# A change to a kernel

A Trainium2 kernel in raw Bass. Each change is traced through the code before it is run; then its result is given, and at the end why.

## The inputs

From the reference program:

~~~python
D_MODEL = 1024
BATCH = 1
SEQ = 128
DEPTH = 4
DEC_BATCH = 1
DEC_SEQ = 512
PAST_LEN = 128
GRID_W = 64
N_MIXERS = 4
HEAD_DIM = 64
N_HEADS = D_MODEL // HEAD_DIM
N_KV = N_HEADS // 4
GQA_GROUP = N_HEADS // N_KV
DIFF_HEADS = D_MODEL // (2 * HEAD_DIM)
POOL_WINDOWS = (2, 4, 8, 16)
POOL_GROUPS = len(POOL_WINDOWS)
POOL_CH = D_MODEL // POOL_GROUPS
WINDOW = 128
Q_BLOCK = 128
D_FF = ((8 * D_MODEL // 3 + 127) // 128) * 128
CONV_W = 3
ROPE_THETA = 10000.0
EPS = 1e-6
NEG = -1e30
N_POOL = (DEPTH + 3) // 4
N_GQA = (DEPTH + 2) // 4
N_DIFF = (DEPTH + 1) // 4
N_WIN = DEPTH // 4
kernel_name = "hybrid_dit_prefix_ctx_step"
F32 = jnp.float32
~~~

The reference program's inputs, by name, type and shape:

~~~text
x_prompt: float32 [1, 128, 1024]
x_sample: float32 [1, 512, 1024]
cache_gqa_k: float32 [1, 1, 128, 4, 64]
cache_gqa_v: float32 [1, 1, 128, 4, 64]
cache_diff_k: float32 [1, 1, 128, 8, 2, 64]
cache_diff_v: float32 [1, 1, 128, 8, 128]
cache_win_k: float32 [1, 1, 128, 4, 64]
cache_win_v: float32 [1, 1, 128, 4, 64]
c: float32 [1, 1024]
c_ctx: float32 [1024]
norm1_g: float32 [4, 1024]
norm2_g: float32 [4, 1024]
w_mod: float32 [4, 1024, 6144]
b_mod: float32 [4, 6144]
ffn_w_in: float32 [4, 1024, 5632]
ffn_conv_w: float32 [4, 3, 5632]
ffn_conv_b: float32 [4, 5632]
ffn_w_out: float32 [4, 2816, 1024]
pool_w: float32 [1, 4, 256, 256]
pool_scale: float32 [1, 1024]
gqa_w_qkv: float32 [1, 1024, 1536]
gqa_q_norm: float32 [1, 64]
gqa_k_norm: float32 [1, 64]
gqa_w_o: float32 [1, 1024, 1024]
diff_w_qkv: float32 [1, 1024, 3072]
diff_q_norm: float32 [1, 64]
diff_k_norm: float32 [1, 64]
diff_lambda_q1: float32 [1, 64]
diff_lambda_k1: float32 [1, 64]
diff_lambda_q2: float32 [1, 64]
diff_lambda_k2: float32 [1, 64]
diff_sub_norm: float32 [1, 128]
diff_w_o: float32 [1, 1024, 1024]
win_w_qkv: float32 [1, 1024, 1536]
win_q_norm: float32 [1, 64]
win_k_norm: float32 [1, 64]
win_sink: float32 [1, 16]
win_w_o: float32 [1, 1024, 1024]
~~~

## The kernel

This version passes the check below. Parts that the changes do not touch are left out, as marked.

~~~python
import math
from contextlib import ExitStack
import numpy as np
import concourse.bass as bass
from concourse import mybir
F32 = mybir.dt.float32
F32R = mybir.dt.float32r
ALU = mybir.AluOpType
ACT = mybir.ActivationFunctionType
AX_X = mybir.AxisListType.X
ds = bass.ds
P = 128
D_MODEL = 1024
SEQ = 128
DEC_SEQ = 512
PAST = 128
DEPTH = 4
# ... lines 18 to 21 left out
GROUP = HEADS // KV_HEADS
# ... lines 23 to 29 left out
KT = D_MODEL // P
# ... lines 31 to 33 left out
TOK = SEQ + DEC_SEQ
HALF = TOK // 2
BANK = 512
UNITS = 8
UNIT = 512
FF_TILES = D_FF // P
ITERS = FF_TILES // 2
MOD_PASSES = 12
# ... lines 42 to 48 left out
FIRST_CHUNK = [sum(MIX_CHUNKS[:l]) + ITERS * l for l in range(DEPTH)]
FFN_CHUNK = [FIRST_CHUNK[l] + MIX_CHUNKS[l] for l in range(DEPTH)]
N_CHUNKS = FFN_CHUNK[-1] + ITERS
V_BMOD, V_N1, V_N2, V_CONV = 0, 48, 56, 64
V_LAYER = V_CONV + ITERS * 4 * 4
V_POOL = DEPTH * V_LAYER
# ... lines 55 to 80 left out
def program(nc, t):
    with ExitStack() as ctx:
# ... lines 83 to 90 left out
        def sem(name):
            return ctx.enter_context(nc.semaphore(name))
# ... lines 93 to 158 left out
        KQ_CACHE, KQ_KC, KQ_QC, KQ_Q = 4, 5, 6, 7
# ... lines 160 to 200 left out
        psA = ctx.enter_context(nc.psum_tensor("psA", [P, 4, BANK], F32))
        psB = ctx.enter_context(nc.psum_tensor("psB", [P, 4, BANK], F32))
# ... lines 203 to 227 left out
        s_mrows = sem("mod_rows_copied")
# ... lines 229 to 240 left out
        s_u = sems("u_evacuated", DEPTH)
        s_conv = sems("conv_done", DEPTH)
        s_silu = sems("silu_done", DEPTH)
        s_gate = sems("gate_done", DEPTH)
        s_ghi = sems("g_hi_ready", DEPTH)
        s_g = sems("g_ready", DEPTH)
        s_o = sems("ffn_out_computed", DEPTH)
        s_oadd = sems("ffn_out_added", DEPTH)
        s_mx = {0: sem("pool_out_computed")}
        s_mxadd = sems("mix_out_added", DEPTH)
# ... lines 251 to 316 left out
        UNIT_AT = {(("c", h) if j == 0 else (h, j)): u for u, (h, j) in enumerate(UNITS_G)}
        SLOTS = range(-1, len(UNITS_G) + 9)
        KEY_PREP, QCTX_PREP, QUERY_PREP, PV_CTX, PV_PARTS = {}, {}, {}, {}, {}
        for g in range(KV_HEADS):
            first = UNIT_AT[GROUP * g, 1]
            QCTX_PREP[first - 1] = g
            QUERY_PREP[first + 2] = 2 * g + 1
            PV_CTX[UNIT_AT["c", g] + 4] = g
            if g < KV_HEADS - 1:
                QUERY_PREP[first + 10] = 2 * g + 2
                KEY_PREP[first + 12], KEY_PREP[first + 14] = (g + 1, 0), (g + 1, 1)
# ... lines 328 to 330 left out
        def g_uses():
# ... lines 332 to 349 left out
            table, last = {}, {}
            for i, (key, bank, who) in enumerate(order):
                table[key] = (i, bank, last.get(bank), who, *counts[key])
                last[bank] = key
# ... lines 354 to 366 left out
        def g_bank(*key):
            bank = G_USES[key][1]
            if key[0] == "pc":
                return psA[:, bank - 4, 3 * P - P // 2:4 * P - P // 2]
# ... lines 371 to 390 left out
        def g_scores(l, u):
            j = UNITS_G[u][1]
            if l == 1 and j:
                half = (NT * P) // 2
                return psA[:, 2 * (u % 2):2 * (u % 2) + 2, 0:half], lambda b: b[:, :].rearrange("p (a n) -> p a n", a=2)
            n = n_probs(l, j)
            return psA[:, 2 * (u % 2), 0:n], lambda b: b[:, 0:n]
# ... lines 398 to 412 left out
        D_BC = {NT * h + 14: ("l", h) for h in range(DIFF_HEADS - 1)}
        D_BC[30], D_BC[45], D_BC[47] = ("c", 0), ("c", 1), ("l", DIFF_HEADS - 1)
        last = max(D_BC)
        D_PROJ = {last - 2: range(0, 2), last - 1: range(2, 4), last: range(4, KT - 1), last + 1: range(KT - 1, KT)}
# ... lines 417 to 436 left out
        def d_uses():
# ... lines 438 to 451 left out
            table, last, n = {}, {}, {"a": 0, "d": 0}
            for i, (key, bank, who) in enumerate(order):
                table[key] = (i, bank, last.get(bank), who)
                last[bank] = key
# ... lines 456 to 490 left out
        def attention_pe(pe, l):
# ... lines 492 to 520 left out
            def scores(u):
# ... lines 522 to 526 left out
                ps = psA[:, 2 * (u % 2):2 * (u % 2) + 2, :].rearrange("p a n -> p (a n)")
# ... lines 528 to 636 left out
        def attention_diff_pe(pe, l, proj_first):
# ... lines 638 to 650 left out
            def scores(u):
# ... lines 652 to 658 left out
                for m in range(2):
                    if u:
                        pe.wait_ge(s_e[l], 2 * u - 1 + m)
                    for i, k0, n in parts:
                        r = slice(m * DH, (m + 1) * DH)
                        ins = pe.matmul(psA[:, 2 * m + i, 0:n], x[r, q0:q0 + P], x[r, k0:k0 + n], start=True, stop=True)
# ... lines 665 to 683 left out
            def mixed(s):
                d_free(pe, "mix", s)
                for part in D_MIX[s]:
# ... lines 687 to 691 left out
                    elif part[0] == "c":
# ... lines 693 to 728 left out
            for s in SLOTS_D:
                if s in (0, 1):
                    keep_on(pe, (5, 9)[s], OUT_LAT)
                elif s % NT == 1 and s + 1 < len(UNITS_D):
# ... lines 733 to 838 left out
        def attention_diff_act(act, own, l, split_first):
            def exp(u):
                h, j = UNITS_D[u]
                for m in range(2):
# ... lines 843 to 846 left out
                    if j:
                        src = psA[:, 2 * m:2 * m + 2, 0:(NT * P) // 2]
                        dst = probs_d[u % 3][m][:, :].rearrange("p (a n) -> p a n", a=2)
                    else:
                        src, dst = psA[:, 2 * m, 0:P], probs_d[u % 3][m][:, 0:P]
# ... lines 852 to 896 left out
        X_BANKS = [(psA, 0), (psA, 2), (psB, 0), (psA, 0), (psA, 2)]
# ... lines 898 to 911 left out
        def pool_pe(pe, product, mod_raw, mod_raw_sum):
# ... lines 913 to 929 left out
            def average_x(d):
# ... lines 931 to 934 left out
                average(lambda j: y_tok[:, j, d * P:(d + 1) * P], d // 2, psA[:, d % 2, :], s_my)
            def average_ctx(half):
                if half:
                    pe.wait_ge(s_minx, half)
                for d in range(4 * half, 4 * half + 4):
                    ins = pe.matmul(psA[:, 2, d % 4 * P:(d % 4 + 1) * P], y_tok[:, 0, d * P:(d + 1) * P],
                                    band_ctx(d // 2), start=True, stop=True)
                ins.then_inc(s_myx, 1)
            def mix(d, out, cols):
                g, n = d // 2, slice(d % 2 * P, (d % 2 + 1) * P)
                for k in range(2):
# ... lines 946 to 948 left out
                    if k == 0:
                        first = ins
                return first, ins
            def mix_lat(d):
# ... lines 953 to 956 left out
                first, ins = mix(d, psB[:, 2 + d % 2, :], (SEQ, TOK))
                if d % 4 == 2:
                    first.then_inc(s_wused, 2)
# ... lines 960 to 963 left out
            def mix_ctx(half):
# ... lines 965 to 969 left out
                for d in range(4 * half, 4 * half + 4):
                    ins = mix(d, psA[:, 3, d % 4 * P:(d % 4 + 1) * P], (0, SEQ))[1]
# ... lines 972 to 1087 left out
        def pool_dve(dve, own, lo_w, mod_raw_copy, mod_raw_bias):
# ... lines 1089 to 1153 left out
            def modulated(d):
# ... lines 1155 to 1159 left out
                dve.scalar_tensor_tensor(out=mixed_in[d % 2][:, :], in0=psA[:, d % 2, :], scalar=mod_a[:, d, 1:2],
                                         in1=shifted[d % 2][:, :], op0=ALU.mult, op1=ALU.add).then_inc(s_min, 1)
            def modulated_ctx(half):
# ... lines 1163 to 1167 left out
                for i in range(4):
                    ins = dve.scalar_tensor_tensor(out=mixed_ctx[:, i, :], in0=psA[:, 2, i * P:(i + 1) * P],
# ... lines 1170 to 1198 left out
            def add_mixed_ctx(half):
                dve.wait_ge(s_mxx, half + 1)
                for i in range(4):
                    d = 4 * half + i
                    x = xT[:, d, CTX0:CTX0 + SEQ]
                    ins = dve.scalar_tensor_tensor(out=x, in0=psA[:, 3, i * P:(i + 1) * P], scalar=pool_gate[:, d, 0:1],
# ... lines 1205 to 1466 left out
        def attention_diff_dve(dve, own, l, lo_first):
# ... lines 1468 to 1481 left out
            def take(kind, h):
# ... lines 1483 to 1485 left out
                first, n = {"k0": (0, 4), "k1": (KQ_CACHE, 3), "q": (KQ_Q, 4)}[kind]
                dve.tensor_copy(kq[h % 2][:, first:first + n, :].rearrange("p a n -> p (a n)"),
                                d_bank(kind, h)[:, 0:n * P]).then_inc(s_td[l], 1)
            def maximum(u, m):
                dve.wait_ge(s_s[l], 2 * u + m + 1)
                i = u % 3
                if UNITS_D[u][1]:
                    own(dve.tensor_reduce(top[i][:, m:m + 1], psA[:, 2 * m:2 * m + 2, 0:(NT * P) // 2],
                                          mybir.AxisListType.XY, ALU.max))
                else:
                    own(dve.tensor_reduce(top[i][:, m:m + 1], psA[:, 2 * m, 0:P], AX_X, ALU.max))
# ... lines 1497 to 1513 left out
            def take_mixed(s):
# ... lines 1515 to 1517 left out
                for n, part in enumerate(parts):
# ... lines 1519 to 1521 left out
                    elif part[0] == "c":
# ... lines 1523 to 1577 left out
        def _(sp):
# ... lines 1579 to 1608 left out
            for i in range(2, MOD_PASSES):
# ... lines 1610 to 1614 left out
            for l in range(DEPTH):
# ... lines 1616 to 1622 left out
                else:
                    nq = QKV_CHUNKS[l]
                    kv = qkv[nq]
                    sp.wait_ge(s_o[l - 1], KT * ITERS)
# ... lines 1627 to 1655 left out
                    load_wo(ITERS * l)
                    if l < DEPTH - 1:
                        load_m(MOD_PASSES * (l + 1), 0)
# ... lines 1659 to 1661 left out
                if l == 0:
                    sp.wait_ge(s_mraw, 2 * MOD_PASSES)
                    load_m(MOD_PASSES, 0)
                cf = FFN_CHUNK[l]
                def ffn_loads(it, last):
                    load_w(it + (cf + 2), 0)
                    if not last:
                        sp.wait_ge(s_wolo, it * 2 + (2 * ITERS * l + 2))
                        load_wo(it + (ITERS * l + 1))
                    if l < DEPTH - 1:
                        sp.wait_ge(s_mraw, it * 2 + 2 * (MOD_PASSES * (l + 1) + 1))
                        load_m(it + (MOD_PASSES * (l + 1) + 1), 0)
                    load_w(it + (cf + 2), 1)
                ffn_loads(0, False)
                with sp.Fori(1, ITERS - 2) as it:
                    ffn_loads(it, False)
                ffn_loads(ITERS - 2, False)
                ffn_loads(ITERS - 1, True)
            for d in range(KT):
                sp.wait_ge(s_oadd[DEPTH - 1], KT * (ITERS - 1) + d + 1)
                sp.dma_start(t["yT"][:, d * COLS:(d + 1) * COLS], xT[:, d, :]).then_inc(s_y, 16)
            sp.wait_ge(s_y, 16 * KT)
            sp.wait_ge(s_kv_out, 32 * (DEPTH - 1))
        @block.gpsimd
        def _(pool):
# ... lines 1687 to 1699 left out
            for l in range(DEPTH):
# ... lines 1701 to 1735 left out
        def _(pe):
            def product(outs, w, x, first, last):
                for n, (wp, xp) in enumerate(((w[0], x[0]), (w[0], x[1]), (w[1], x[0]))):
                    for o, (a, b) in outs:
                        ins = pe.matmul(o, wp, xp[:, a:b], start=first and n == 0, stop=last and n == 2)
# ... lines 1741 to 1743 left out
            def mod_half(pair, g, loads, outs):
                pe.wait_ge(s_m[pair][g], loads * 16)
                n = 2 * P // len(outs)
                for c, out in enumerate(outs):
                    for k in range(KT):
                        q = slice(32 * (k % 4), 32 * (k % 4 + 1))
                        ins = pe.matmul(out[q, :], cond[:, k, :], m_stage[pair][:, g, k, c * n:(c + 1) * n],
                                        start=(k < 4), stop=(k >= 4))
                ins.then_inc(s_mraw, 1)
            def mod_sum(rows, outs):
                pe.wait_ge(s_mrows, rows)
# ... lines 1755 to 1757 left out
            def mod_raw(i):
                if i >= 2:
                    pe.wait_ge(s_modok, i - 1)
                for g in range(2):
                    mod_half(i % 2, g, i // 2 + 1, [psB[:, 1 - i % 2, 2 * P * g:2 * P * (g + 1)]])
            def mod_raw_sum(i):
                mod_sum(i + 1, [psB[:, 1 - i % 2, c * P:(c + 1) * P] for c in range(4)])
            def mod_ffn(l, it, g):
                mod_half(0, g, it + (6 + MOD_PASSES * l + 1),
                         beside(g))
            def mod_ffn_sum(l, it):
                mod_sum(it * 2 + (MOD_PASSES * (2 * l + 1) + 2), beside(0) + beside(1))
            def mod_gap(l, it):
                for g in range(2):
                    mod_half(0, g, it + (6 + MOD_PASSES * l + 1),
                             [psA[:, 2 * g + c, 3 * P:4 * P] for c in range(2)])
            def mod_gap_sum(l, it, outs=None):
                mod_sum(it * 2 + (MOD_PASSES * (2 * l + 1) + 2), outs or [psA[:, c, 3 * P:] for c in range(4)])
            def norm_pe(n, gap=None):
                if gap is not None:
                    mod_gap(*gap)
                if n > 1:
                    keep_on(pe, (11 if n % 2 else 5) if gap is not None else 20, psA[:, 0, :])
                if n == 1:
                    pe.wait_ge(s_modok, MOD_PASSES - 2)
# ... lines 1783 to 1812 left out
            for l in range(DEPTH):
                c0 = FIRST_CHUNK[l]
                if l:
                    norm_pe(2 * l, (l - 1, MOD_PASSES - 1))
# ... lines 1817 to 1819 left out
                else:
                    def qkv_hi(i, k):
                        o, col = psA[:, i % 4, :], i % NT * P
# ... lines 1823 to 1825 left out
                    def qkv_lo(i, k):
                        o, col = psA[:, i % 4, :], i % NT * P
# ... lines 1828 to 1831 left out
                        for i in range(4):
                            qkv_hi(i, k)
                        pe.wait_ge(s_h, KT * (2 * l - 1) + k + 1)
                        for i in range(4):
                            ins = qkv_lo(i, k)
                            if k == KT - 1:
                                ins.then_inc(s_qp[l], 1)
                    for c in range(QKV_CHUNKS[l]):
                        for j in range(NT):
                            i = c * NT + j
                            if i < 4:
                                continue
                            pe.wait_ge(s_qe[l], i - 3)
                            for k in range(KT):
                                if j == 0:
                                    pe.wait_ge(s_wlo, UNITS * (c0 + c) + k + 1)
                                qkv_hi(i, k)
                                ins = qkv_lo(i, k)
                                if j == NT - 1 and k < KT - 1:
                                    ins.then_inc(s_wused, 1)
                            if j < NT - 1:
                                ins.then_inc(s_qp[l], 1)
                            else:
                                ins.then_inc(s_wused, 1)
                    cp = c0 + QKV_CHUNKS[l]
                    def proj_first(ks):
                        proj_tiles(l, cp, 0, (h_hi, h_lo, halves(psA if l == 2 else psB, 0)), ks, ATT_READY[l])
                    if l == 2:
                        attention_diff_pe(pe, l, proj_first)
                    else:
                        attention_pe(pe, l)
                        proj_first(range(KT))
                    for dt in range(1, KT):
                        if dt >= 2:
                            pe.wait_ge(s_mxadd[l], dt - 1)
                        proj_tiles(l, cp + dt // 4, dt, (h_hi, h_lo, halves(psB, dt % 2)))
                norm_pe(2 * l + 1, (l, 0) if 1 <= l < DEPTH - 1 else None)
                cf = FFN_CHUNK[l]
                def u_tile(it, ft, first):
                    if not (first and ft < 2):
                        pe.wait_ge(s_u[l], it * 4 + (ft - 1))
                    proj_tiles(l, it + cf, ft, (h_hi, h_lo, halves(psA, ft % 2)))
                def first_u_tiles():
                    if l == 0:
                        mod_raw_sum(10)
                    for k in range(KT):
                        if k % 4 == 0:
                            pe.wait_ge(s_wlo, UNITS * cf + k // 4 + 3)
                        if l == 0 and k == 3:
                            mod_raw(11)
                        if l == 0 and k == 5:
                            mod_raw_sum(11)
                        pe.wait_ge(s_hhi, KT * 2 * l + k + 1)
                        for ft in range(2):
                            u, c = 2 * ft + k // 4, (k % 4) * P
                            for n, w in enumerate((w_hi, w_lo)):
                                for o, (a, b) in halves(psA, ft):
                                    pe.matmul(o, w[:, u, c:c + P], h_hi[:, k, a:b], start=(k == 0 and n == 0), stop=False)
                        pe.wait_ge(s_h, KT * 2 * l + k + 1)
                        for ft in range(2):
                            u, c = 2 * ft + k // 4, (k % 4) * P
                            for o, (a, b) in halves(psA, ft):
                                ins = pe.matmul(o, w_hi[:, u, c:c + P], h_lo[:, k, a:b], start=False, stop=(k == KT - 1))
                            if ft == 0 and k in (3, 7):
                                ins.then_inc(s_wused, 1)
                    ins.then_inc(s_wused, 2)
                def out_pass(it, last=False):
                    gh, gl = (g_hi_last, g_lo_last) if last else (g_hi, g_lo)
                    pe.wait_ge(s_g[l], it * 2 + 2)
                    if not last:
                        pe.wait_ge(s_wolo, it * 2 + (2 * ITERS * l + 2))
                    for d in range(KT):
                        if last and d % (KT // 2) == 0:
                            pe.wait_ge(s_wolo, it * 2 + (2 * ITERS * l + 1 + d // (KT // 2)))
                        if last and l < DEPTH - 1:
                            if d == 3:
                                mod_gap_sum(l, it)
                            if d == KT - 1:
                                pe.wait_ge(s_modok, it + (MOD_PASSES * (l + 1) + 1))
                        if d == 0 and l < DEPTH - 1 and not last:
# ... lines 1912 to 1924 stand in the diff
                                          (gh[:, f, :], gl[:, f, :]), f == 0, f == 1)
                        ins.then_inc(s_o[l], 1)
                def ffn_iter(it, first):
                    if first:
                        first_u_tiles()
                    else:
                        u_tile(it, 0, first)
                        u_tile(it, 1, first)
                    if not first:
                        out_pass(it - 1)
                    elif l == 0:
# ... lines 1936 to 1943 stand in the diff
                        mod_ffn_sum(l, 0)
                ffn_iter(0, True)
                ffn_iter(1, False)
                with pe.Fori(2, ITERS - 1) as it:
                    ffn_iter(it, False)
                for ft in range(4):
                    u_tile(ITERS - 1, ft, False)
                out_pass(ITERS - 2)
                out_pass(ITERS - 1, True)
        @block.scalar
        def _(act):
            own = Steps(act, s_act)
            def split_w(c, units, waits=None):
                for u in units:
                    if waits is not None:
                        act.wait_ge(s_wused, waits + u + 1)
                    act.wait_ge(s_w[u // 4], c * 16 + 16)
                    act.activation(w_hi[:, u, :], w_stage[:, u, :], ACT.Copy).then_inc(s_whi, 1)
            def square(n, d):
                l, second = n // 2, n % 2
                m = n - 1
                if n == 1:
                    act.wait_ge(s_mxxadd, d // 4 + 1)
                if second:
                    act.wait_ge(s_mxadd[l], d + 1)
                    if d == 0 and l:
                        act.wait_ge(s_kv_out, 32 * l)
                else:
                    act.wait_ge(s_oadd[l - 1], KT * (ITERS - 1) + d + 1)
                if d >= 3:
                    act.wait_ge(s_sqsum, (KT - 2) * m + d - 2)
                dst = sq_sum if d == 0 else sq[d % 2]
                act.activation(dst[:, :], xT[:, d, :], ACT.Square).then_inc(s_sq, 1)
            def norm_act(n):
                l, second = n // 2, n % 2
                for d in range(0 if not second else KT - 1 if l else KT, KT):
                    square(n, d)
                b = MOD_SH2 if second else MOD_SH1
                for d in range(KT):
                    act.wait_ge(s_xs, KT * (n - 1) + d + 1)
                    for i, (o, c, w) in enumerate(((0, CTX0, SEQ), (SEQ, LAT0, DEC_SEQ))):
                        ins = act.activation(h_hi[:, d, o:o + w], xs[d % 2][:, c:c + w], ACT.Identity,
                                             bias=mod[l % 2][:, b + d, i:i + 1])
                        if i == 0:
                            own(ins)
                    ins.then_inc(s_hhi, 1)
            act.wait_ge(s_small, 32)
            act.wait_ge(s_pool, 2)
            act.activation(cond[:, :, 0:2], vec[:, V_COND:V_SUM].rearrange("p (k i) -> p k i", i=2),
                           ACT.Silu).then_inc(s_cond, 1)
            for l in range(DEPTH):
                if l:
                    norm_act(2 * l)
                c0 = FIRST_CHUNK[l]
                if l == 0:
                    pool_act(act, own, split_w, square)
                else:
                    nq = QKV_CHUNKS[l]
                    kv = qkv[nq]
                    normed = {(c, j): (i, n) for i, (c, j, n) in enumerate(NORMED[l])}
                    for c in range(nq):
                        for j in range(NT):
                            i = c * NT + j
                            between = {2: range(0, 4), 3: range(4, 6), 4: range(6, UNITS)} if c == 0 else {4: range(UNITS)}
                            if c < nq - 1:
                                split_w(c0 + c + 1, between.get(j, ()), waits=UNITS * (c0 + c))
                            if j < NT - 1:
                                act.wait_ge(s_qp[l], c * (NT - 1) + j + 1)
                            else:
                                act.wait_ge(s_wused, UNITS * (c0 + c + 1))
                            ps = psA[:, i % 4, :]
                            if (c, j) in normed:
                                k, n = normed[c, j]
                                if k >= 2:
                                    act.wait_ge(s_qms[l], k - 1)
                                own(act.activation(qkv_sq[k % 2][:, 0:n * DH], ps[:, 0:n * DH], ACT.Square))
                            act.activation(kv[:, j, c * UNIT:(c + 1) * UNIT], ps, ACT.Copy).then_inc(s_qe[l], 1)
                    act.wait_ge(s_qkv, l)
                    cw = c0 + nq
                    (attention_diff_act if l == 2 else attention_act)(act, own, l, lambda units: split_w(cw, units))
# ... lines 2024 to 2031 left out
                def evac(it, ft, first):
                    act.wait_ge(s_wused, it * UNITS + (UNITS * cf + 2 * ft + 2))
                    if not (first and ft < 2):
                        act.wait_ge(s_conv[l], it * 4 + (ft - 1))
                    ctx, lat = tokens(psA, ft % 2)
                    act.activation(u_raw[ft % 2][:, CTX0:CTX0 + SEQ], ctx, ACT.Copy)
                    act.activation(u_raw[ft % 2][:, LAT0:LAT0 + DEC_SEQ], lat, ACT.Copy).then_inc(s_u[l], 1)
# ... lines 2039 to 2048 left out
                def ffn_iter(it, first, last):
                    for p in range(2):
                        evac(it, 2 * p, first)
                        if not last:
                            split_next(it, 2 * p)
                        evac(it, 2 * p + 1, first)
                        if not last:
                            split_next(it, 2 * p + 1)
                        silu(it, p)
                        if p == 0:
                            if not first:
                                act.wait_ge(s_o[l], it * KT)
                            act.wait_ge(s_wo, it * 16 + 16 * (ITERS * l + 1))
# ... lines 2062 to 2064 left out
                def ffn_last(it):
                    for ft in range(4):
# ... lines 2067 to 2069 left out
                        if l < DEPTH - 1:
# ... lines 2071 to 2074 left out
                    act.wait_ge(s_wo, it * 16 + 16 * (ITERS * l + 1))
# ... lines 2076 to 2083 left out
                with act.Fori(2, ITERS - 1) as it:
                    ffn_iter(it, False, False)
                ffn_last(ITERS - 1)
        @block.vector
        def _(dve):
# ... lines 2089 to 2110 left out
            def mod_raw_copy(i):
# ... lines 2112 to 2114 left out
                dve.tensor_copy(mod_rows[:, :, :].rearrange("p a n -> p (a n)"), psB[:, 1 - i % 2, :]).then_inc(s_mrows, 1)
            def mod_raw_bias(i):
                mod_bias(0, FIRST_ORDER[i], psB[:, 1 - i % 2, :].rearrange("p (i q j) -> p i j q", i=4, q=4)[:, :, 0:2, :], i + 1)
            def mod_copy_ffn(l, it, g, ps=psB):
                dve.wait_ge(s_mraw, it * 2 + (2 * MOD_PASSES * (l + 1) + g + 1))
                dve.wait_ge(s_mod, it + MOD_PASSES * (l + 1))
                dve.tensor_copy(mod_rows[:, 2 * g:2 * g + 2, :],
                                blocks[:, g, 0:8:7, :] if ps is psB else ps[:, 2 * g:2 * g + 2, 3 * P:4 * P]
                                ).then_inc(s_mrows, 1)
            def norm_dve(n):
# ... lines 2125 to 2127 left out
                gap = None if n in (1, 2 * DEPTH - 1) else (l - 1, MOD_PASSES - 1) if not second else (l, 0)
# ... lines 2129 to 2141 left out
                dve.wait_ge(s_modok, MOD_PASSES - 2 if n == 1 else MOD_PASSES * (l + 1) - (not second))
# ... lines 2143 to 2146 left out
                if gap is not None:
                    for g in range(2):
                        mod_copy_ffn(*gap, g, psA)
# ... lines 2150 to 2177 left out
                for d in range(KT):
                    if d + 1 < KT:
                        scaled(d + 1)
                    if d == 0 and gap is not None:
                        mod_bias(gap[0] + 1, gap[1], psB[:, 1, :].rearrange("p (i q j) -> p i j q", i=4, q=4)[:, :, 0:2, :],
                                 gap[1] + MOD_PASSES * (gap[0] + 1) + 1)
# ... lines 2184 to 2202 left out
            own.wait()
            for l in range(DEPTH):
                if l:
                    norm_dve(2 * l)
                c0 = FIRST_CHUNK[l]
                md = mod[l % 2]
                if l == 0:
                    pool_dve(dve, own, lo_w, mod_raw_copy, mod_raw_bias)
                else:
                    qkv_dve(dve, own, lo_w, l)
                    cw = c0 + QKV_CHUNKS[l]
                    def lo_first(units):
                        for u in units:
                            lo_w(u, UNITS * cw + u + 1)
                    (attention_diff_dve if l == 2 else attention_dve)(dve, own, l, lo_first)
                    lo_first(range(2, UNITS))
                    for dt in range(KT):
                        dve.wait_ge(s_wused, UNITS * (cw + dt // 4) + 2 * (dt % 4) + 2)
                        add_out(dt % 2, dt, md[:, MOD_G1:MOD_G1 + KT, :], s_mxadd[l],
                                psA if l == 2 and dt == 0 else psB)
                        for u in (2 * (dt % 4), 2 * (dt % 4) + 1):
                            lo_w(u, UNITS * (cw + dt // 4 + 1) + u + 1)
                if l:
                    dve.wait_ge(s_kv_out, 32 * l)
                else:
                    norm_dve(1)
                for b in u_raw:
                    own(dve.memset(b[:, 0:1], 0.0))
                    own(dve.memset(b[:, LAT0 - 1:LAT0], 0.0))
                    own(dve.memset(b[:, COLS - 2:COLS], 0.0))
                if l == 0:
                    own.wait()
                if l:
                    norm_dve(2 * l + 1)
                cf = FFN_CHUNK[l]
                def convolve(it, ft, between=(None, None)):
                    dve.wait_ge(s_u[l], it * 4 + (ft + 1))
                    u, o = u_raw[ft % 2], conv[ft % 2]
                    v = it * 16 + (l * V_LAYER + V_CONV + 4 * ft)
                    n = COLS - 2
                    own(dve.tensor_scalar(o[:, 1:1 + n], u[:, 1:1 + n], vcol(v + 1), vcol(v + 3), ALU.mult, ALU.add))
                    if between[0] is not None:
                        out_add(it - 1, between[0])
                    own.wait()
                    own(dve.scalar_tensor_tensor(out=o[:, 1:1 + n], in0=u[:, 0:n], scalar=vcol(v),
                                                 in1=o[:, 1:1 + n], op0=ALU.mult, op1=ALU.add))
                    if between[1] is not None:
                        out_add(it - 1, between[1])
                    own.wait()
                    dve.scalar_tensor_tensor(out=o[:, 1:1 + n], in0=u[:, 2:2 + n], scalar=vcol(v + 2),
                                             in1=o[:, 1:1 + n], op0=ALU.mult, op1=ALU.add).then_inc(s_conv[l], 1)
                def gate(it, p):
                    dve.wait_ge(s_silu[l], it * 2 + (p + 1))
                    dve.wait_ge(s_conv[l], it * 4 + (2 * p + 2))
                    for o, c, w in ((0, CTX0, SEQ), (SEQ, LAT0, DEC_SEQ)):
                        ins = dve.tensor_tensor(gated[:, o:o + w], conv[0][:, c:c + w], conv[1][:, c:c + w], ALU.mult)
                    ins.then_inc(s_gate[l], 1)
                def glo(it, p, hi=g_hi, dst=g_lo):
                    dve.wait_ge(s_gate[l], it * 2 + (p + 1))
                    dve.wait_ge(s_ghi[l], it * 2 + (p + 1))
                    dve.tensor_tensor(dst[:, p, :], gated[:, :], hi[:, p, :].bitcast(F32), ALU.subtract).then_inc(s_g[l], 1)
                def out_add(it, d):
                    dve.wait_ge(s_o[l], it * KT + (d + 1))
                    add_out(d % 2, d, md[:, MOD_G2:MOD_G2 + KT, :], s_oadd[l])
                def lo_next(it, ft):
                    for u in (2 * ft, 2 * ft + 1):
                        lo_w(u, it * UNITS + (UNITS * (cf + 1) + u + 1))
                def ffn_iter(it, first, last):
                    convolve(it, 0)
                    if not last:
                        lo_next(it, 0)
                    convolve(it, 1, (None, None) if first else (0, 1))
                    if not first:
                        out_add(it - 1, 2)
                    gate(it, 0)
                    if not first:
                        out_add(it - 1, 3)
                        out_add(it - 1, 4)
                    if not last:
                        lo_next(it, 1)
# ... lines 2283 to 2290 stand in the diff
                    for f in range(2):
                        dve.wait_ge(s_wohi, it * 2 + (2 * ITERS * l + f + 1))
                        dve.tensor_tensor(wo_lo[:, f, :], wo_stage[:, f, :], wo_hi[:, f, :].bitcast(F32),
                                          ALU.subtract).then_inc(s_wolo, 1)
                    glo(it, 0)
                    convolve(it, 2)
                    if not last:
                        lo_next(it, 2)
                    convolve(it, 3)
                    gate(it, 1)
                    if l < DEPTH - 1 and not (first and l):
                        mod_bias(l + 1, it, blocks[:, :, 0:8:7, :].rearrange("p a b (q j) -> p a b j q", q=4)[:, :, :, 0:2, :], it + (MOD_PASSES * (l + 1) + 1))
                    glo(it, 1)
                    if not last:
                        lo_next(it, 3)
                ffn_iter(0, True, False)
                ffn_iter(1, False, False)
                per = 4 * 2 + KT + (l < DEPTH - 1)
                own_before = own.n
                with dve.Fori(2, ITERS - 1) as it:
                    own.loop = (it - 2) * per
                    ffn_iter(it, False, False)
                assert own.n - own_before == per
                own.loop = 0
                own.n = own_before + per * (ITERS - 3)
                def ffn_last(it):
                    more = l < DEPTH - 1
                    for p in range(2):
                        convolve(it, 2 * p)
                        if more:
                            lo_next(it, 2 * p)
                        convolve(it, 2 * p + 1, (None, 0) if p else (None, None))
                        if p:
                            out_add(it - 1, 1)
                        gate(it, p)
                        if p:
                            out_add(it - 1, 2)
                            out_add(it - 1, 3)
                        elif more:
                            lo_next(it, 1)
                        glo(it, p, g_hi_last, g_lo_last)
                    for d in range(4, KT):
                        out_add(it - 1, d)
                        if d in (5, 7):
                            half = d // 7
                            c = slice(half * UNIT, (half + 1) * UNIT)
                            dve.wait_ge(s_wohi, it * 2 + (2 * ITERS * l + half + 1))
                            dve.tensor_tensor(wo_lo[:, :, c], wo_stage[:, :, c], wo_hi[:, :, c].bitcast(F32),
                                              ALU.subtract).then_inc(s_wolo, 1)
                    for d in range(KT):
                        out_add(it, d)
                        if d == 0 and more:
                            mod_copy_ffn(l, it, 0, psA)
                            mod_copy_ffn(l, it, 1, psA)
                        if d == 2 and more:
                            lo_next(it, 3)
                        if d == 4 and more:
                            mod_bias(l + 1, it, mod_parts(psA), it + (MOD_PASSES * (l + 1) + 1))
                ffn_last(ITERS - 1)
def _chunk(w):
    return w.reshape(KT, P, UNIT).transpose(1, 0, 2).reshape(P, -1)
def _tile_chunk(w):
    return w.reshape(KT, P, 4, P).transpose(1, 2, 0, 3).reshape(P, -1)
def _layout(x):
    weights = np.zeros((N_CHUNKS, P, UNITS * UNIT), np.float32)
    pool = weights[0].reshape(P, 4, 2, 2, 256)
    pool[:, :, :, 0, :] = x["pool_w"][0].reshape(4, 2, P, 256).transpose(2, 0, 1, 3)
    for l, name in ((1, "gqa"), (2, "diff"), (3, "win")):
        c = FIRST_CHUNK[l]
        for i in range(QKV_CHUNKS[l]):
            weights[c + i] = _chunk(x[f"{name}_w_qkv"][0][:, i * UNIT:(i + 1) * UNIT])
        for i in range(2):
            weights[c + QKV_CHUNKS[l] + i] = _tile_chunk(x[f"{name}_w_o"][0][:, i * UNIT:(i + 1) * UNIT])
    for l in range(DEPTH):
        w = x["ffn_w_in"][l].reshape(KT, P, 2, ITERS, 2, P).transpose(3, 1, 4, 2, 0, 5)
        weights[FFN_CHUNK[l]:FFN_CHUNK[l] + ITERS] = w.reshape(ITERS, P, -1)
    w_out = x["ffn_w_out"].reshape(DEPTH * ITERS, 2, P, D_MODEL).transpose(0, 2, 1, 3).reshape(DEPTH * ITERS, P, -1)
    w_mod = x["w_mod"].reshape(DEPTH, KT, P, MOD_PASSES, 2, 2 * P).transpose(0, 3, 2, 4, 1, 5)
    w_mod = w_mod.reshape(DEPTH * MOD_PASSES, P, 2, -1)
    vec = np.zeros((P, V_ALL), np.float32)
    for l in range(DEPTH):
# ... lines 2372 to 2376 left out
        taps = taps.reshape(4, 2, ITERS, 2, P).transpose(4, 2, 3, 1, 0)
        vec[:, v + V_CONV:v + V_LAYER] = taps.reshape(P, -1)
    vec[:, V_POOL:V_COND] = x["pool_scale"][0].reshape(KT, P).T
    both = np.stack([x["c_ctx"], x["c"][0]])
# ... lines 2381 to 2437 left out
~~~

## The check

Each version is built for the chip and then run in the instruction-level simulator with its race detector on. The run must end, and the outputs must be finite and agree with the reference within bounds. A version can fail by a data race, a semaphore race, a deadlock, NaN or inf, wrong values, a read of memory that it has not written, or a refusal by the build. The simulator fills memory that was never written with NaN and refuses most reads of bytes that still belong to an earlier tile.

## Change 1, to the kernel above

~~~diff
--- before.py
+++ after.py
@@ -1912,13 +1912,14 @@
                             pe.wait_ge(s_modok, it + (MOD_PASSES * (l + 1) + 1))
                         if not (isinstance(it, int) and it == 0 and d < 2):
                             pe.wait_ge(s_oadd[l], it * KT + (d - 1))
-                        if d >= KT - 2 and l < DEPTH - 1 and not last:
+                        if l < DEPTH - 1 and not last:
                             if isinstance(it, int) and it == ITERS - 2:
-                                pe.wait_ge(s_u[l], 4 * ITERS)
-                                mod_half(0, d % 2, it + (6 + MOD_PASSES * l + 2),
-                                         [psA[:, 2 * (d % 2) + c, 3 * P:4 * P] for c in range(2)])
-                            else:
-                                mod_ffn(l, it + 1, d % 2)
+                                if d == KT - 2:
+                                    pe.wait_ge(s_u[l], 4 * ITERS)
+                                    mod_gap(l, it + 1)
+                            elif d == KT // 2:
+                                pe.wait_ge(s_u[l], it * 4 + 6)
+                                mod_gap(l, it + 1)
                         for f in range(2):
                             ins = product(halves(psB, d % 2),
                                           (wo_hi[:, f, d * P:(d + 1) * P], wo_lo[:, f, d * P:(d + 1) * P]),
@@ -1936,8 +1937,11 @@
                         pe.wait_ge(s_modok, MOD_PASSES)
                         mod_ffn(l, 0, 0)
                         mod_ffn(l, 0, 1)
+                    if not first and l < DEPTH - 1:
+                        pe.wait_ge(s_mrows, it * 2 + (MOD_PASSES * (2 * l + 1) + 2))
                     u_tile(it, 2, first)
                     if not first and l < DEPTH - 1:
+                        pe.wait_ge(s_oadd[l], it * KT)
                         mod_ffn_sum(l, it)
                     u_tile(it, 3, first)
                     if first and l == 0:
@@ -2283,8 +2287,9 @@
                     if not first:
                         for d in range(5, KT):
                             out_add(it - 1, d)
-                            if d >= KT - 2 and l < DEPTH - 1:
-                                mod_copy_ffn(l, it, d % 2)
+                            if d == 5 and l < DEPTH - 1:
+                                mod_copy_ffn(l, it, 0, psA)
+                                mod_copy_ffn(l, it, 1, psA)
                     elif l == 0:
                         mod_copy_ffn(l, 0, 0)
                         mod_copy_ffn(l, 0, 1)
~~~

### Trace

**Step 1. The hunks.**
- Hunk A (PE, `out_pass`): for `l < 3` and not `last`, the raw modulation matmuls leave psB's `beside(g)` at d = 6, 7. They go to `mod_gap(l, it + 1)` in psA banks 0..3, columns 384:512, at d = 4 after a new wait on `s_u`. For it = ITERS-2 both halves sit at d = 6.
- Hunk B (PE, `ffn_iter`): a new `s_mrows` wait before `u_tile(it, 2)`, and a new wait `s_oadd[l] >= it*KT` before `mod_ffn_sum`.
- Hunk C (DVE, `ffn_iter`): both row copies run after `out_add(it-1, 5)` and read psA instead of psB.

Constants: D_FF = 2816, so FF_TILES = 22 and ITERS = 11. KT = 8, MOD_PASSES = 12.

**Step 2. Does `mod_gap` overwrite a u tile that ACT has yet to read?** In iteration it, PE issues `u_tile(it,0)`, `u_tile(it,1)`, then `out_pass(it-1)`. The u tiles use `halves(psA, ft % 2)`, a bank pair each; the column layout is in a left-out line, so overlap with 384:512 is assumed. `evac` increments `s_u` once per tile, in its last activation. With argument it-1 the new wait is (it-1)*4+6 = it*4+2. For it = 1 that is 6: four tiles of iteration 0 and two of iteration 1. For it = 5 it is 22 = 20+2, and for it = 9, 38 = 36+2. Both live tiles are evacuated at that value, so the columns are dead whatever the layout.

**Step 3. Accumulation bits in psA.** `mod_half` gives n = 256/2 = 128 and writes out[q] with `start=(k < 4)`. The four starts for one c hit four different 32-partition quadrants, and k = 4..7 then accumulate into those quadrants. Each c has a bank of its own, 2g+c. On the PSUM page of the Trainium skill, a starting matmul clears its bank over the quadrants it writes. Here no quadrant of a bank sees two open groups, and the u groups in these banks ended with `stop`. The product group of psB at d = 4 opens only after `mod_gap`.

**Step 4. Does the following `u_tile` trample rows before DVE copies them?** `u_tile(it,2)` writes psA banks 0, 1, and its own wait covers only ACT's evacuation. Hunk B puts `s_mrows >= it*2 + 12*(2l+1) + 2` before it. Count for l = 0: 12 raw copies, then two per pass, so pass it ends at 12 + 2*it + 2. At it = 1 that is 16, both copies of pass 1. For l = 1 the base is 36 = 12 + 24, which agrees. `mod_copy_ffn` increments on the copy itself, so the wait means that the reads are over. Banks 2, 3 come with `u_tile(it,3)`, later still on the same queue.

**Step 5. Do the copies read finished data, in the right shape?** `mod_copy_ffn(l, it, g, psA)` waits `s_mraw >= it*2 + 24*(l+1) + g + 1`. Each `mod_half` increments once, on its last matmul, and the tensor engine page states that matmuls complete in program order. The copy of g = 0 may run while PE writes g = 1, but the banks are 0, 1 against 2, 3. The source `ps[:, 2g:2g+2, 384:512]` is [128, 2, 128], fitting `mod_rows[:, 2g:2g+2, :]`, with banks 2g+c in the same c order as the loop in `mod_half`. One PSUM input to VectorE and an SBUF output are legal. ACT's next psA access is `evac(it,2)`, behind `u_tile(it,2)`, thus behind the copies.

**Step 6. Does `mod_ffn_sum` collide with DVE's reads of psB?** It still writes `beside(0) + beside(1)`. Previously copy 1 followed `out_add(it-1,7)`, so the row wait implied the adds. Now the copies precede adds 6 and 7, and that implication is lost. The new `s_oadd[l] >= it*KT` restores it: at it = 1 it is 8, all eight adds of pass 0; at it = 9 it is 72. `out_pass` itself relies on `s_oadd` for reuse of the same banks. The remaining reader, `mod_bias`, is covered before the next `out_pass` product by `s_modok >= it + 12*(l+1) + 1` under `d == 0`.

**Step 7. Can the new waits close a cycle?** PE at d = 4 of `out_pass(it-1)` needs `evac(it,1)`. On ACT that follows `evac(it,0)` and `split_next(it,0)`; ACT's `s_o >= it*KT` wait comes after `silu(it,0)`, later than `evac(it,1)`. `evac(it,1)` needs `s_conv >= 4*it`, the last convolution of iteration it-1, which is already behind. The body of `split_next` is left out; by its place `split_next(it,0)` needs the first half of chunk it+1, whose `load_w` call starts `ffn_loads(it-1)`, ahead of any row-pass wait of that call.

On DVE, `out_add(it-1,5)` needs d = 5, which PE reaches after `s_oadd` shows adds 0..3 for that pass. Those precede the copies. The copies need `s_mraw` from d = 4 and `s_mod >= it + 12*(l+1)`; the increment of `s_mod` is not printed, but its count matches the sums already issued. PE's d = 7 needs adds 0..5, not the copies. PE then waits for the rows, which DVE delivers before add 6. Add 6 needs only d = 6, and add 7 only d = 7. The wait for eight adds stands after `u_tile(it,2)`, and DVE reaches add 7 without needing that tile: `convolve(it,2)` comes afterwards. No cycle.

**Step 8. Weight stage for the earlier matmuls.** `mod_gap(l, it+1)` waits `s_m[0][g] >= 16*(it+1+6+12l+1)`, the same number `mod_ffn(l, it+1, g)` used. The load is issued in `ffn_loads(it)` after `s_mraw` shows pass it consumed, an event of the preceding iteration. Thus d = 4 instead of d = 6 adds no dependence on a later PE step.

**Step 9. First, last and loop trips.** `Fori(2, 10)` covers it = 2..9, so the loop's out passes are 1..8. `out_pass(0)` has integer 0, not 9, and takes the `elif`. `out_pass(9)` takes the integer branch at d = 6: `s_u >= 44`, all tiles evacuated, then `mod_gap(l,10)`, whose loads value 9+6+12l+2 equals the old one. `ffn_last` copies psA after `out_add(10,0)`, unchanged. For l = 0, pass 0 keeps psB on both engines. For l = 3 all new PE and DVE lines are switched off. `mod_copy_ffn` carries no `own(...)`, so `per` and its assertion keep their count.

**Step 10. Weighing.** Every producer and consumer pair moved to psA has a counted wait on both sides, and the order lost on psB is restored explicitly. The riskiest new access is `mod_gap` writing psA banks that hold u tiles; `pe.wait_ge(s_u[l], it * 4 + 6)` closes it in front, and the `s_mrows` wait before `u_tile(it, 2)` closes it behind. Residual doubt lies in left-out lines (`beside`, `split_next`, `mod_sum`). The forecast is that the version passes.

Verdict before the run: it passes the check (chance of passing: 90 in 100).

### Result

The version passed the check. It also gave the right result on a Trainium2 chip.

## Why change 1 passed

A near version failed with a data race:

~~~text
PsumBankConflict: PSUM bank conflict (core 0): PE WRITE(psB) and the earlier DVE READ(psB) both use PSUM bank 4, partitions 0-31, and nothing orders them: the earlier instruction is DVE instruction #219 and engine PE is only synchronized with DVE instructions through #217.
[cut]
~~~

From that version to this one:

~~~diff
--- before.py
+++ after.py
@@ -1942,4 +1942,5 @@
                     u_tile(it, 2, first)
                     if not first and l < DEPTH - 1:
+                        pe.wait_ge(s_oadd[l], it * KT)
                         mod_ffn_sum(l, it)
                     u_tile(it, 3, first)
~~~

The easiest place to break was psB under `mod_ffn_sum`. That call still writes `beside(0) + beside(1)`, in psB, while DVE's `out_add` reads psB for the output tiles.

Before the change the row copies came at `d >= KT - 2`, so the second copy followed `out_add(it-1, 7)`. A PE wait on the row count then implied that all eight adds were done. The change moves both copies to `d == 5`, ahead of adds 6 and 7, so the row count no longer covers those two. `pe.wait_ge(s_oadd[l], it * KT)` restores the order: for it = 1 it asks for 8, all the adds of pass 0.

The near version lacks only that line. Its run reports a PE write to psB and an earlier DVE read of psB in bank 4, partitions 0-31, with PE synchronized only through DVE instruction #217 while the reader is #219. Likely #217 is the second row copy and #219 belongs to add 6: bank 4 is psB's first bank, and an add of even d takes the tile `d % 2` = 0. The message does not name them.

The rule is from the message and the PSUM page: two engines on one bank and quadrant need an order, whatever the columns.

On psA, `s_u` at `it * 4 + 6` guards the gap matmuls in front and the `s_mrows` wait guards the copies behind.

The trace in hindsight. The forecast was right. Step 6 decided it: it saw that moving the copies drops the order over adds 6 and 7, and that the `s_oadd` wait restores it; the near version's message confirms that. Step 2's counts hold (6, 22, 38), as do step 4's (16 at it = 1, base 36 for l = 1).

Step 7's "PE's d = 7 needs adds 0..5, not the copies" holds: in `out_pass` the wait on `s_oadd[l]` at `it * KT + (d - 1)` asks for six adds of the pass at d = 7, and for no copy.

Step 7 rested on the left-out body of `split_next` and step 6 on the unseen `beside`; step 2 assumed an overlap, so its conclusion did not need the column layout. The pass and the chip run settle the doubts over these for this version.

To carry over. When a change moves a signalling copy earlier among PSUM reads on the same engine, list the reads that the old signal implied were finished, and check that a wait still covers each, directly or by implication, before the bank is next written.
